# A change to a kernel

A Trainium2 kernel in raw Bass for eight cores. Each change is traced through the code before it is run; then its result is given, and at the end why.

## The inputs

From the reference program:

~~~python
D_MODEL = 1024
BATCH = 4
SEQ = 8192
DEPTH = 1
ATTN_HEADS = 8
HEAD_DIM = 64
ATTN_QK_WIDTH = ATTN_HEADS * 2 * HEAD_DIM
ATTN_V_WIDTH = ATTN_HEADS * 2 * HEAD_DIM
ATTN_WIDTH = ATTN_V_WIDTH
CONV_WIDTH = D_MODEL
CONV_K = 3
N_BRANCHES = 2
NUM_BUCKETS = 32
MAX_DISTANCE = 128
Q_BLOCK = 128
DEEPNORM_ALPHA = (2.0 * DEPTH) ** 0.25
DEEPNORM_BETA = (8.0 * DEPTH) ** -0.25
LN_EPS = 1e-5
RMS_EPS = 1e-5
NEG_INF = -1e30
IN_WIDTHS = [ATTN_QK_WIDTH, ATTN_QK_WIDTH, ATTN_V_WIDTH, ATTN_WIDTH,
             CONV_WIDTH, CONV_WIDTH, CONV_WIDTH, CONV_WIDTH]
IN_SPLITS = [int(s) for s in np.cumsum(IN_WIDTHS)[:-1]]
IN_TOTAL = int(sum(IN_WIDTHS))
kernel_name = "hybrid_diffattn_shortconv_gated_merge"
def setup_inputs(seed: int = 0) -> dict:
    key = jax.random.key(seed)
    ks = jax.random.split(key, 24)
    f32 = jnp.float32
    d = D_MODEL
    x = jax.random.normal(ks[0], (BATCH, SEQ, d), f32)
    c = jax.random.normal(ks[1], (BATCH, d), f32)
    w_ada = jax.random.normal(ks[2], (DEPTH, d, 3 * d), f32) * (d ** -0.5) * 0.1
    b_ada = jax.random.normal(ks[3], (DEPTH, 3 * d), f32) * 0.02
    col_scale = [1.0, 1.0, DEEPNORM_BETA, 1.0, 1.0, 1.0, DEEPNORM_BETA, 1.0]
    pieces = [jax.random.normal(kk, (DEPTH, d, wdt), f32) * (d ** -0.5) * sc
              for kk, wdt, sc in zip(jax.random.split(ks[4], len(IN_WIDTHS)), IN_WIDTHS, col_scale)]
    w_in = jnp.concatenate(pieces, axis=-1)
    lambda_q1 = jax.random.normal(ks[5], (DEPTH, HEAD_DIM), f32) * 0.1
    lambda_k1 = jax.random.normal(ks[6], (DEPTH, HEAD_DIM), f32) * 0.1
    lambda_q2 = jax.random.normal(ks[7], (DEPTH, HEAD_DIM), f32) * 0.1
    lambda_k2 = jax.random.normal(ks[8], (DEPTH, HEAD_DIM), f32) * 0.1
    subln_gain = 1.0 + 0.02 * jax.random.normal(ks[9], (DEPTH, 2 * HEAD_DIM), f32)
    rel_bias = jax.random.normal(ks[10], (NUM_BUCKETS, ATTN_HEADS), f32) * 0.3
    conv_w = jax.random.normal(ks[11], (DEPTH, CONV_K, CONV_WIDTH), f32) * (CONV_K ** -0.5)
    w_branch = jax.random.normal(ks[12], (DEPTH, N_BRANCHES, ATTN_WIDTH, d), f32) * (ATTN_WIDTH ** -0.5) * DEEPNORM_BETA
    w_gate = jax.random.normal(ks[13], (DEPTH, d, N_BRANCHES * d), f32) * (d ** -0.5)
    b_gate = jax.random.normal(ks[14], (DEPTH, N_BRANCHES * d), f32) * 0.1
    w_out = jax.random.normal(ks[15], (DEPTH, d, d), f32) * (d ** -0.5) * DEEPNORM_BETA
    ln_gain = 1.0 + 0.02 * jax.random.normal(ks[16], (DEPTH, d), f32)
    ln_bias = 0.02 * jax.random.normal(ks[17], (DEPTH, d), f32)
    return {"x": x, "c": c, "w_ada": w_ada, "b_ada": b_ada, "w_in": w_in,
            "lambda_q1": lambda_q1, "lambda_k1": lambda_k1, "lambda_q2": lambda_q2, "lambda_k2": lambda_k2,
            "subln_gain": subln_gain, "rel_bias": rel_bias, "conv_w": conv_w, "w_branch": w_branch,
            "w_gate": w_gate, "b_gate": b_gate, "w_out": w_out, "ln_gain": ln_gain, "ln_bias": ln_bias}
~~~

## The kernel

This version passes the check below. Parts that the changes do not touch are left out, as marked.

~~~python
import math
from contextlib import ExitStack
import numpy as np
import concourse.bass as bass
import concourse.mybir as mybir
from concourse.bass_utils import run_bass_kernel_spmd
F32 = mybir.dt.float32
BF16 = mybir.dt.bfloat16
ALU = mybir.AluOpType
AF = mybir.ActivationFunctionType
AX = mybir.AxisListType
D = 1024
S = 8192
NCORES = 8
LN_EPS = 1e-5
RMS_EPS = 1e-5
LAMBDA_INIT = 0.8 - 0.6 * math.exp(0.0)
ALPHA = 2.0 ** 0.25
NF = 512
class _Op:
    __slots__ = ("eng", "fn", "dma", "deps", "need", "sem", "val", "prev", "idx")
class Sched:
    NP = 12
# ... lines 24 to 40 left out
    def family(k):
        return (k if isinstance(k, str) else k[0]).rstrip("0123456789")
    def add(self, eng, fn, reads=(), writes=(), dma=False):
        op = _Op()
        op.eng, op.fn, op.dma = eng, fn, dma
        op.need, op.sem, op.val, op.prev = False, None, None, 0
        op.idx = self.n
        self.n += 1
        cand = []
        wset = set(writes)
        for k in reads:
            if k in wset:
                continue
            w = self.lastw.get(k)
            if w is not None:
                cand.append(w)
        for k in wset:
            w = self.lastw.get(k)
            if w is not None:
                cand.append(w)
            cand.extend(self.readers.get(k, ()))
        for k in list(reads) + list(wset):
            if k in self.touched:
                continue
            self.touched.add(k)
            f = self.family(k)
            self.fam.setdefault(f, []).append(k)
            for g in self.alias.get(f, ()):
                for k2 in self.fam.get(g, ()):
                    w = self.lastw.get(k2)
                    if w is not None:
                        cand.append(w)
                    cand.extend(self.readers.get(k2, ()))
        latest = {}
        deps = []
        seen = set()
        for d in cand:
            if id(d) in seen:
                continue
            seen.add(id(d))
            if d.dma:
                deps.append(d)
                continue
            if d.eng == "pe" and eng == "pe" and not dma:
                continue
            cur = latest.get(d.eng)
            if cur is None or d.idx > cur.idx:
                latest[d.eng] = d
        for d in latest.values():
            d.need = True
            deps.append(d)
        op.deps = deps
        for k in wset:
            self.lastw[k] = op
            self.readers[k] = []
        for k in reads:
            if k not in wset:
                self.readers.setdefault(k, []).append(op)
        self.ops.append(op)
        return op
    def dma(self, eng, out, in_, reads=(), writes=()):
        return self.add(eng, lambda e: e.dma_start(out=out, in_=in_), reads, writes, dma=True)
    def _pool(self, q):
        if q not in self.dpool:
            self.dpool[q] = [self.es.enter_context(self.nc.semaphore(f"d_{q}_{i}")) for i in range(self.NP)]
            self.dval[q] = [0] * self.NP
            self.dcnt[q] = 0
        return self.dpool[q]
    def run(self):
        nc = self.nc
        ops, self.ops = self.ops, []
        for op in ops:
            if op.dma:
# ... lines 114 to 116 left out
                slot = i % self.NP
                op.sem = pool[slot]
                op.prev = self.dval[op.eng][slot]
                self.dval[op.eng][slot] += 16
                op.val = self.dval[op.eng][slot]
            elif op.need:
                if op.eng not in self.sem:
                    self.sem[op.eng] = self.es.enter_context(nc.semaphore(f"s_{op.eng}"))
# ... lines 125 to 132 left out
        def mk(e):
            def body(eng):
                waited = sched.waited.setdefault(e, {})
                for op in by.get(e, ()):
                    w = {}
                    for d in op.deps:
# ... lines 139 to 141 left out
                        if k not in w or w[k][1] < d.val:
                            w[k] = (d.sem, d.val)
                    if op.dma and op.prev > 0:
                        k = id(op.sem)
                        if k not in w or w[k][1] < op.prev:
# ... lines 147 to 156 left out
                if e in sched.dpool:
                    for slot, sem in enumerate(sched.dpool[e]):
                        v = sched.dval[e][slot]
                        k = id(sem)
                        if v > 0 and waited.get(k, 0) < v:
                            eng.wait_ge(sem, v)
                            waited[k] = v
            return body
        with nc.Block() as block:
            block.tensor(mk("pe"))
            block.scalar(mk("act"))
            block.vector(mk("dve"))
            block.gpsimd(mk("pool"))
            block.sync(mk("sp"))
class Mem:
    def __init__(self, nc, sc):
        self.nc, self.sc = nc, sc
        self.cur = 0
        self.dead = []
    class Scope:
        def __init__(self, mem):
            self.mem = mem
        def __enter__(self):
            self.es = ExitStack()
            self.base = self.mem.cur
            self.live = []
            return self
        def __exit__(self, *a):
            self.mem.dead += self.live
            self.mem.cur = self.base
            self.es.close()
        def __call__(self, name, shape, dt=F32):
            m = self.mem
            n = 4 if dt == F32 else 2
            for d in shape[1:]:
                n *= d
# ... lines 193 to 196 left out
            for g, a, b in m.dead:
                if a < hi and lo < b:
                    m.sc.alias.setdefault(f, set()).add(g)
            self.live.append((f, lo, hi))
            return self.es.enter_context(m.nc.sbuf_tensor(name, list(shape), dt))
    def scope(self):
        return Mem.Scope(self)
def MM(out, lhsT, rhs, start=True, stop=True):
    return lambda e: e.matmul(out, lhsT, rhs, start=start, stop=stop)
def TR(out, in_, idn):
    return lambda e: e.transpose(out, in_, idn)
def ACTV(out, in_, func, bias=None, scale=None):
    kw = {}
    if bias is not None:
        kw["bias"] = bias
    if scale is not None:
        kw["scale"] = scale
    return lambda e: e.activation(out, in_, func, **kw)
def TT(out, in0, in1, op):
    return lambda e: e.tensor_tensor(out, in0, in1, op)
def TS(out, in0, s1, s2, op0, op1=None):
    if op1 is None:
        return lambda e: e.tensor_scalar(out, in0, s1, None, op0)
    return lambda e: e.tensor_scalar(out, in0, s1, s2, op0, op1)
def STT(out, in0, scalar, in1, op0, op1):
    return lambda e: e.scalar_tensor_tensor(out, in0, scalar, in1, op0, op1)
def CP(out, in_):
    return lambda e: e.tensor_copy(out, in_)
def MSET(out, v):
    return lambda e: e.memset(out, v)
def build_nc():
    nc = bass.Bass("TRN2", target_bir_lowering=False)
    def din(name, shape, dt=F32):
        return nc.dram_tensor(name, list(shape), dt, kind="ExternalInput").ap()
# ... lines 231 to 253 left out
    out = nc.dram_tensor("out", [4096, D], F32, kind="ExternalOutput").ap()
    skind = "Internal"
    kT_scr = nc.dram_tensor("kT_scr", [8, 128, S], BF16, kind=skind).ap()
    v_scr = nc.dram_tensor("v_scr", [8, 128, 64, 130], BF16, kind=skind).ap()
    qT_scr = nc.dram_tensor("qT_scr", [8, 128, 4096], BF16, kind=skind).ap()
    uT_scr = nc.dram_tensor("uT_scr", [8, 128, 8, 512], BF16, kind=skind).ap()
    o_scr = nc.dram_tensor("o_scr", [4096, D], BF16, kind=skind).ap()
    ya_scr = nc.dram_tensor("ya_scr", [8, 128, 8, 512], BF16, kind=skind).ap()
    yc_scr = nc.dram_tensor("yc_scr", [8, 128, 8, 512], BF16, kind=skind).ap()
    fp_scr_t = nc.dram_tensor("fp_scr", [8, NF], F32, kind=skind)
    fp_scr = fp_scr_t.ap()
    with ExitStack() as es:
        sc = Sched(nc, es)
        mem = Mem(nc, sc)
        PS = [es.enter_context(nc.psum_tensor(f"ps{i}", [128, 1024], F32)) for i in range(4)]
        PSB = [p.bitcast(BF16) for p in PS]
        def bk(i, h=None):
            if h is None:
                return [("ps", i, 0), ("ps", i, 1)]
            return [("ps", i, h)]
        def pv(b, n=512):
            return PS[b[0]][:, b[1] * 512: b[1] * 512 + n]
        psrot = [4]
        def next_bank():
            i = psrot[0] % 8
            psrot[0] += 1
            return (i // 2, i % 2)
        ev = [0]
        def evac(out_ap, in_ap, reads, writes, scale=None, bias=None):
            ev[0] += 1
            if ev[0] % 2 == 0:
                if scale is None:
                    sc.add("dve", CP(out_ap, in_ap), reads=reads, writes=writes)
                elif bias is None:
                    sc.add("dve", TS(out_ap, in_ap, scale, None, ALU.mult), reads=reads, writes=writes)
                else:
                    sc.add("dve", TS(out_ap, in_ap, scale, bias, ALU.mult, ALU.add), reads=reads, writes=writes)
            else:
                if scale is None:
                    sc.add("act", ACTV(out_ap, in_ap, AF.Copy), reads=reads, writes=writes)
                elif bias is None:
                    sc.add("act", ACTV(out_ap, in_ap, AF.Copy, scale=scale), reads=reads, writes=writes)
                else:
                    sc.add("act", ACTV(out_ap, in_ap, AF.Identity, bias=bias, scale=scale), reads=reads, writes=writes)
        def bn(out_ap, in_ap, reads, writes):
            sc.add("dve", lambda e: e.bn_stats(out_ap, in_ap), reads=reads, writes=writes)
        def bna(out_ap, in_ap, reads, writes):
            sc.add("dve", lambda e: e.bn_aggr(out_ap, in_ap), reads=reads, writes=writes)
        def wsrc(w, c0, n=256):
            return w[:, c0:c0 + n].rearrange("(k p) c -> p k c", p=128)
        sp_ = es.enter_context(mem.scope())
        ident_f = sp_("ident_f", [128, 128])
        ident = sp_("ident", [128, 128], BF16)
        mhalf = sp_("mhalf", [128, 16])
        modc = sp_("modc", [128, 16])
        scale1 = sp_("scale1", [128, 8])
        G1 = sp_("G1", [128, D])
        neglam = sp_("neglam", [128, 1])
        gain08 = sp_("gain08", [128, 128])
        uTh = sp_("uTh", [128, 8, 128], BF16)
        hmask = sp_("hmask", [128, 128])
        TPb = sp_("TPb", [128, 8, 4, 64], BF16)
        convw = sp_("convw", [128, 8, 3])
        bgate = sp_("bgate", [128, 16])
        ccol = sp_("ccol", [128, 8])
        QORD = [0, 11, 1, 10, 2, 9, 3, 15, 4, 14, 5, 13, 6, 12, 7, 8]
        UORD = [x_ for y_ in range(8) for x_ in (15 - y_, y_)]
        with mem.scope() as sba:
            wq = sba("wq", [128, 8, 1024], BF16)
            wk = sba("wk", [128, 8, 1024], BF16)
            wv = sba("wv", [128, 8, 1024], BF16)
            uT = [sba(f"uT{i}", [128, 8, 512], BF16) for i in range(2)]
            uo = [sba(f"uo{i}", [128, 8, 512], BF16) for i in range(2)]
            ksb = [sba("ksb0", [128, 8, 512], BF16)]
            xt = [sba(f"xt{i}", [128, 4, D]) for i in range(2)]
            stg = [sba(f"stgA{i}", [128, 8, 256]) for i in range(2)]
            xn = [sba(f"xn{i}", [128, 4, D], BF16) for i in range(2)]
            ksb.append(sba("ksb1", [128, 8, 512], BF16))
            stats = [sba(f"stats{i}", [128, 4, 12]) for i in range(2)]
            mv = [sba(f"mv{i}", [128, 4, 2]) for i in range(2)]
            rstd = [sba(f"rstd{i}", [128, 4]) for i in range(2)]
            sth = sba("sth", [128, 12])
            mvh = sba("mvh", [128, 2])
            rsh = sba("rsh", [128, 1])
            with mem.scope() as sb0:
                crep = sb0("crep", [128, 8, 128])
                prod = sb0("prod", [128, 8, 128])
                bac = sb0("bac", [128, 24])
                lv = sb0("lv", [128, 4, 64])
                lt = sb0("lt", [128, 2, 64])
                ls = sb0("ls", [128, 2])
                le = sb0("le", [128, 2])
                gcol = sb0("gcol", [128, 128])
                rba = sb0("rba", [33, 8])
                aug = sb0("aug", [33, NF])
                nrb = sb0("nrb", [8, 1])
                fps = sb0("fps", [8, NF])
                TPf = sb0("TPf", [128, 8, 2, 64])
                def ld_x(t):
                    s = t % 2
                    sc.dma("sp", xt[s][:], x_kv[t * 512:(t + 1) * 512, :].rearrange("(a p) d -> p a d", p=128),
                           writes=[("xt", s)])
                ring = [uo[0], uo[1], ksb[0], ksb[1]]
                ringk = [[("uo", 0, 0), ("uo", 0, 1)], [("uo", 1, 0), ("uo", 1, 1)],
                         [("ksb", 0, m) for m in range(8)], [("ksb", 1, m) for m in range(8)]]
                ringf = [r.bitcast(F32)[:].rearrange("p k c -> p (k c)") for r in ring]
                def ld_ada(k):
                    sc.dma("sp", ringf[k % 4], w_ada[k * 128:(k + 1) * 128, 0:2048], writes=ringk[k % 4])
                ctr = [0]
                wq_a = ([(wk, "wk", 1024, c0) for c0 in range(0, 1024, 256)]
                        + [(wv, "wv", 2048, c0) for c0 in range(0, 1024, 256)]
                        + [(wq, "wq", 0, c0) for c0 in range(0, 1024, 256)])
                def pump_wa(n):
                    for _ in range(n):
                        if wq_a:
                            dst_, key_, base_, c0_ = wq_a.pop(0)
                            s_ = ctr[0] % 2
                            ctr[0] += 1
                            sc.dma("sp", stg[s_][:], wsrc(w_in, base_ + c0_), writes=[("stgA", s_)])
                            if s_ == 0:
                                sc.add("act", ACTV(dst_[:, :, c0_:c0_ + 256], stg[s_][:], AF.Copy), reads=[("stgA", s_)],
                                       writes=[(key_, c0_ // 256)])
                            else:
                                sc.add("dve", CP(dst_[:, :, c0_:c0_ + 256], stg[s_][:]), reads=[("stgA", s_)],
                                       writes=[(key_, c0_ // 256)])
                sc.dma("sp", crep[:], c_rep, writes=["crep"])
                ld_x(0)
                for k in range(4):
                    ld_ada(k)
                sc.dma("act", ident_f[:], ident_in, writes=["ident_f"])
                sc.dma("act", bac[:], b_ada_col, writes=["bac"])
                sc.dma("act", rba[0:32, :], rel_bias, writes=["rba0"])
                sc.dma("act", nrb[:], rb31, writes=["nrb"])
                sc.dma("act", aug[:], a_aug, writes=["aug"])
                sc.dma("act", lv[:], lamv, writes=["lv"])
                sc.dma("act", gcol[:], gain_rep, writes=["gcol"])
                sc.dma("act", ccol[:], c_col, writes=["ccol"])
                sc.dma("act", hmask[:], halo_mask, writes=["hmask"])
                sc.dma("act", convw[:], conv_col, writes=["convw"])
                sc.dma("act", bgate[:], b_gate_col, writes=["bgate"])
                sc.add("dve", CP(ident[:], ident_f[:]), reads=["ident_f"], writes=["ident"])
                sc.add("dve", MSET(mhalf[:], -0.5), writes=["mhalf"])
                sc.add("dve", MSET(rba[32:33, :], -30000.0), writes=["rba1"])
                sc.add("dve", TS(gain08[:], gcol[:], 1.0 - LAMBDA_INIT, None, ALU.mult), reads=["gcol"], writes=["gain08"])
                sc.add("dve", TS(nrb[:], nrb[:], -1.0, None, ALU.mult), writes=["nrb"])
# ... lines 399 to 401 left out
                sc.add("dve", lambda e: e.reduce_sum(ls[:, 1:2], lt[:, 1, :], AX.X), reads=["lt1"], writes=["ls1"])
                sc.add("act", ACTV(le[:], ls[:], AF.Exp), reads=["ls0", "ls1"], writes=["le"])
                sc.add("dve", STT(neglam[:], le[:, 1:2], -LAMBDA_INIT, le[:, 0:1], ALU.add, ALU.subtract),
                       reads=["le"], writes=["neglam"])
                sc.add("pe", MM(PS[2][0:8, 0:NF], rba[:, :], aug[:, :]), reads=["rba0", "rba1", "aug"], writes=bk(2, 0))
                sc.add("act", ACTV(fps[:], PS[2][0:8, 0:NF], AF.Exp, bias=nrb[:, 0:1]), reads=["nrb"],
                       writes=bk(2, 0) + ["fps"])
                sc.dma("act", fp_scr, fps[:], reads=["fps"], writes=["fp_scr"])
                for hf in range(2):
                    for dl in range(2):
                        sc.dma("act", TPf[64 * hf:64 * hf + 64, :, dl, :],
                               bass.AP(fp_scr_t, hf * 256 + 128 * (1 - dl), [[1, 64], [NF, 8], [1, 64]]),
                               reads=["fp_scr"], writes=[("TPf", hf, dl)])
                def ln_stats(s):
                    for a in range(4):
                        for hh in range(2):
                            bn(stats[s][:, a, hh * 6:(hh + 1) * 6], xt[s][:, a, hh * 512:(hh + 1) * 512],
                               [("xt", s)], [("stats", s, a, hh)])
                        bna(mv[s][:, a, :], stats[s][:, a, :], [("stats", s, a, 0), ("stats", s, a, 1)], [("mv", s, a)])
                    sc.add("dve", TS(rstd[s][:], mv[s][:, :, 1], LN_EPS, None, ALU.add),
                           reads=[("mv", s, a) for a in range(4)], writes=[("rstd", s)])
                    sc.add("pool", TT(rstd[s][:], rstd[s][:], mhalf[:, 0:4], ALU.pow), reads=["mhalf"],
                           writes=[("rstd", s)])
                    for a in range(4):
                        sc.add("dve", TS(xn[s][:, a, :], xt[s][:, a, :], mv[s][:, a, 0:1], rstd[s][:, a:a + 1],
                                         ALU.subtract, ALU.mult),
                               reads=[("xt", s), ("mv", s, a), ("rstd", s)], writes=[("xn", s, a)])
                ln_stats(0)
                for k in range(8):
                    for cb in range(4):
                        sc.add("pe", MM(PS[cb // 2][:, (cb % 2) * 512:(cb % 2 + 1) * 512], crep[:, k, :],
                                        ringf[k % 4][:, cb * 512:(cb + 1) * 512], start=(k == 0), stop=(k == 7)),
                               reads=ringk[k % 4] + ["crep"], writes=bk(cb // 2, cb % 2))
                    if k < 4:
                        ld_ada(k + 4)
                    if k in (0, 1):
                        pump_wa(1)
                for i in range(2):
                    sc.add("dve", TT(prod[:], PS[i][:].rearrange("p (b x) -> p b x", b=8),
                                     bass.AP(ident_f, 0, [[128, 128], [0, 8], [1, 128]]), ALU.mult),
                           reads=["ident_f"], writes=bk(i) + ["prod"])
                    sc.add("dve", (lambda o_, i_: lambda e: e.reduce_sum(o_, i_, AX.X))(modc[:, 8 * i:8 * i + 8], prod[:]),
                           reads=["prod"], writes=[("modc", i)])
                    sc.add("dve", TT(modc[:, 8 * i:8 * i + 8], modc[:, 8 * i:8 * i + 8], bac[:, 8 * i:8 * i + 8], ALU.add),
                           reads=["bac"], writes=[("modc", i)])
                sc.add("dve", TS(scale1[:], modc[:, 8:16], 1.0, None, ALU.add), reads=[("modc", 1)], writes=["scale1"])
                mk_ = [("modc", 0), "scale1"]
                pump_wa(2)
                ld_x(1)
                sc.add("dve", MSET(TPb[:, :, 0, :], 0.0), writes=["TPb0"])
                sc.add("dve", MSET(TPb[:, :, 3, :], 1.0), writes=["TPb3"])
            qsb = sba("qsb", [128, 8, 512], BF16)
            vsb = [sba(f"vsb{i}", [128, 4, 8, 130], BF16) for i in range(2)]
            def ln_uT(s):
                for dmc in range(8):
                    b = next_bank()
                    for a in range(4):
                        sc.add("pe", TR(PSB[b[0]][:, b[1] * 1024 + a * 128: b[1] * 1024 + (a + 1) * 128],
                                        xn[s][:, a, dmc * 128:(dmc + 1) * 128], ident[:]),
                               reads=[("xn", s, a), "ident"], writes=bk(*b))
                    evac(uT[s][:, dmc, :], PSB[b[0]][:, b[1] * 1024: b[1] * 1024 + 512],
                         reads=mk_, writes=bk(*b) + [("uT", s, dmc)],
                         scale=scale1[:, dmc:dmc + 1], bias=modc[:, dmc:dmc + 1])
            KT, VT, QT = [None, None], [None, None], [None, None]
            def load_piece(h, pc):
                hs = h % 2
                sc.dma("sp", QT[hs][:, pc * 1024:(pc + 1) * 1024], qT_scr[h][:, pc * 1024:(pc + 1) * 1024],
                       reads=[("qT_scr", 2 * pc), ("qT_scr", 2 * pc + 1)], writes=[("QT", hs, pc)])
                sc.dma("sp", KT[hs][:, pc * 2048:(pc + 1) * 2048], kT_scr[h][:, pc * 2048:(pc + 1) * 2048],
                       reads=[("kT_scr", t) for t in range(4 * pc, 4 * pc + 4)], writes=[("KT", hs, pc)])
                sc.dma("sp", VT[hs][:, pc * 16:(pc + 1) * 16, :], v_scr[h][:, pc * 16:(pc + 1) * 16, :],
                       reads=[("v_scr", t, a) for t in range(4 * pc, 4 * pc + 4) for a in range(4)],
                       writes=[("VT", hs, pc)])
            def a_tile(t):
                s = t % 2
                j = t // 2
                o = j % 2
                ln_uT(s)
                if t == 0:
                    sc.add("dve", CP(TPb[:, :, 1:3, :], TPf[:, :, :, ::-1]),
                           reads=[("TPf", hf, dl) for hf in range(2) for dl in range(2)], writes=["TPb"])
                    for i in range(2):
                        sc.add("pool", MSET(vsb[i][:, :, :, 128:130], 1.0), writes=[("vsb1", i)])
                if t + 1 < 16:
                    ln_stats((t + 1) % 2)
                if t + 2 < 16:
                    ld_x(t + 2)
                sc.add("pool", CP(uo[o][:, :, s * 256:(s + 1) * 256].rearrange("p k (b x) -> p k b x", b=4),
                                  uT[s][:].rearrange("p k (b x) -> p k b x", b=4)[:, :, :, 0:64]),
                       reads=[("uT", s, d) for d in range(8)], writes=[("uo", o, s)])
                for m in range(8):
                    pump_wa(1)
                    b = next_bank()
                    for k in range(8):
                        sc.add("pe", MM(pv(b), wk[:, k, m * 128:(m + 1) * 128], uT[s][:, k, :],
                                        start=(k == 0), stop=(k == 7)),
                               reads=[("uT", s, k), ("wk", m // 2)], writes=bk(*b))
                    evac(ksb[s][:, m, :], pv(b), reads=[], writes=bk(*b) + [("ksb", s, m)])
                sc.dma("sp", kT_scr[:, :, t * 512:(t + 1) * 512].rearrange("m p n -> p m n"), ksb[s][:],
                       reads=[("ksb", s, m) for m in range(8)], writes=[("kT_scr", t)])
                for a in range(4):
                    for cn in range(2):
                        b = next_bank()
                        for k in range(8):
                            sc.add("pe", MM(pv(b), uT[s][:, k, a * 128:(a + 1) * 128],
                                            wv[:, k, cn * 512:(cn + 1) * 512], start=(k == 0), stop=(k == 7)),
                                   reads=[("uT", s, k), ("wv", 2 * cn), ("wv", 2 * cn + 1)], writes=bk(*b))
                        evac(vsb[s][:, a, cn * 4:(cn + 1) * 4, 0:128], pv(b).rearrange("p (h d) -> p h d", h=4),
                             reads=[], writes=bk(*b) + [("vsb", s, a, cn)])
                    sc.dma("sp", v_scr[:, :, t * 4 + a, :].rearrange("h p d -> p h d"), vsb[s][:, a, :, :],
                           reads=[("vsb", s, a, cn) for cn in range(2)] + [("vsb1", s)], writes=[("v_scr", t, a)])
                if s == 1:
                    uok = [("uo", o, 0), ("uo", o, 1)]
                    sc.dma("sp", uT_scr[j], uo[o][:], reads=uok, writes=[("uT_scr", j)])
                    for m in range(8):
                        pump_wa(1)
                        b = next_bank()
                        for k in range(8):
                            sc.add("pe", MM(pv(b), wq[:, k, m * 128:(m + 1) * 128], uo[o][:, k, :],
                                            start=(k == 0), stop=(k == 7)),
                                   reads=uok + [("wq", m // 2)], writes=bk(*b))
                        evac(qsb[:, m, :], pv(b), reads=[], writes=bk(*b) + [("qsb", m)], scale=0.125)
                    sc.dma("sp", qT_scr[:, :, j * 512:(j + 1) * 512].rearrange("m p n -> p m n"), qsb[:],
                           reads=[("qsb", m) for m in range(8)], writes=[("qT_scr", j)])
            a_tile(0)
            a_tile(1)
            with mem.scope() as sbg:
                gw = [sbg(f"gw{i}", [128, D]) for i in range(2)]
                for k in range(8):
                    i = k % 2
                    sc.dma("sp", gw[i][:], w_ada[k * 128:(k + 1) * 128, 2048:3072], writes=[("gw", i)])
                    a_tile(2 + k)
                    if k == 0:
                        sc.add("dve", TS(G1[:], gw[i][:], ccol[:, k:k + 1], None, ALU.mult),
                               reads=[("gw", i), "ccol"], writes=["G1"])
                    else:
                        sc.add("dve", STT(G1[:], gw[i][:], ccol[:, k:k + 1], G1[:], ALU.mult, ALU.add),
                               reads=[("gw", i), "ccol"], writes=["G1"])
                ones_f = gw[0][:, 0:128]
                sc.add("dve", MSET(ones_f, 1.0), writes=[("gw", 0)])
                sc.dma("sp", gw[1][:], b_ada_g, writes=[("gw", 1)])
                a_tile(10)
                gb = [next_bank() for _ in range(2)]
                for hf in range(2):
                    sc.add("pe", MM(pv(gb[hf]), ones_f, G1[:, hf * 512:(hf + 1) * 512]), reads=["G1", ("gw", 0)],
                           writes=bk(*gb[hf]))
                for hf in range(2):
                    cs = slice(hf * 512, (hf + 1) * 512)
                    sc.add("dve", STT(G1[:, cs], pv(gb[hf]), 1.0, gw[1][:, cs], ALU.add, ALU.add), reads=[("gw", 1)],
                           writes=bk(*gb[hf]) + ["G1"])
            with mem.scope() as sbh:
                xh = sbh("xh", [128, D])
                xhn = sbh("xhn", [128, D], BF16)
                sc.dma("sp", xh[:], x_halo, writes=["xh"])
                a_tile(11)
                for hh in range(2):
                    bn(sth[:, hh * 6:(hh + 1) * 6], xh[:, hh * 512:(hh + 1) * 512], ["xh"], [("sth", hh)])
                bna(mvh[:], sth[:], [("sth", 0), ("sth", 1)], ["mvh"])
                sc.add("dve", TS(rsh[:], mvh[:, 1:2], LN_EPS, None, ALU.add), reads=["mvh"], writes=["rsh"])
                sc.add("pool", TT(rsh[:], rsh[:], mhalf[:, 0:1], ALU.pow), reads=["mhalf"], writes=["rsh"])
                a_tile(12)
                sc.add("dve", TS(xhn[:], xh[:], mvh[:, 0:1], rsh[:, 0:1], ALU.subtract, ALU.mult),
                       reads=["xh", "mvh", "rsh"], writes=["xhn"])
                a_tile(13)
                for dmc in range(8):
                    b = next_bank()
                    sc.add("pe", TR(PSB[b[0]][:, b[1] * 1024: b[1] * 1024 + 128], xhn[:, dmc * 128:(dmc + 1) * 128],
                                    ident[:]),
                           reads=["xhn", "ident"], writes=bk(*b))
                    evac(uTh[:, dmc, :], PSB[b[0]][:, b[1] * 1024: b[1] * 1024 + 128], reads=mk_,
                         writes=bk(*b) + [("uTh", dmc)], scale=scale1[:, dmc:dmc + 1], bias=modc[:, dmc:dmc + 1])
                a_tile(14)
            a_last = a_tile
        s1 = es.enter_context(mem.scope())
        wX = s1("wX", [128, 32768], BF16)
        wXv = wX[:].rearrange("p (k c) -> p k c", k=8)
        uTc = [s1(f"uTc{i}", [128, 8, 512], BF16) for i in range(2)]
        stgW = s1("stgW", [128, 8, 256])
        with mem.scope() as sbb:
            KT[0] = sbb("KT0", [128, S], BF16)
            VT[0] = sbb("VT0", [128, 64, 130], BF16)
            QT[0] = sbb("QT0", [128, 4096], BF16)
            NPB = 7
            PB = [sbb(f"PB{i}", [128, 2, 2, 256], BF16) for i in range(NPB)]
            for fam_, old_ in (("KT", ("xt",)), ("VT", ("xt", "stgA")), ("QT", ("stgA",))):
                assert sc.alias[fam_] == set(old_), (fam_, sc.alias[fam_])
            for pc in range(3):
                load_piece(0, pc)
            a_last(15)
            load_piece(0, 3)
            QT[1] = sbb("QT1", [128, 4096], BF16)
            KT[1] = sbb("KT1", [128, S], BF16)
            VT[1] = sbb("VT1", [128, 64, 130], BF16)
            NE = 4
            RL = [sbb(f"RL{i}", [128, 2, 2]) for i in range(NE)]
            NR = [sbb(f"NR{i}", [128, 2]) for i in range(NE)]
            T2 = [sbb(f"TX{i}", [128, 2, 128]) for i in range(NE)]
            XO = [sbb(f"XO{i}", [128, 2, 128]) for i in range(NE)]
            BS = [sbb(f"BS{i}", [128, 2, 6]) for i in range(NE)]
            MV = [sbb(f"MV{i}", [128, 2, 2]) for i in range(NE)]
            MQ = [sbb(f"MQ{i}", [128, 2]) for i in range(NE)]
            ON = [sbb(f"ON{i}", [128, 2, 128], BF16) for i in range(NE)]
            LAG = 2
            units = []
            post = {}
            strip = 0
            for h in range(8):
                for jj in (QORD if h == 0 else UORD):
                    for u in range(2 * jj + 2):
                        units.append((h, jj, u, strip))
                    last = len(units) - 1
                    for n_, nm in ((2, "x"), (3, "b"), (4, "o")):
                        post.setdefault(last + LAG + n_ - 1, []).append((nm, h, jj, strip))
                    strip += 1
            NU = len(units)
            def stage1(n):
                h, jj, u, st = units[n]
                s = n % 2
                hs = h % 2
                c0 = 128 if u == 2 * jj + 1 else 0
                qs = slice(jj * 256 + c0, (jj + 1) * 256)
                for a in range(2):
                    kb = 2 * u + a
                    for m in range(2):
                        rows = slice(64 * m, 64 * m + 64)
                        sc.add("pe", MM(PS[s][:, m * 512 + a * 256 + c0:m * 512 + a * 256 + 256],
                                        KT[hs][rows, kb * 128:(kb + 1) * 128], QT[hs][rows, qs]),
                               reads=[("KT", hs, kb // 16), ("QT", hs, jj // 4)], writes=bk(s, m))
            def stage2(n):
                h, jj, u, st = units[n]
                s = n % 2
                if jj == 14 and u == 4 and h + 1 < 8:
                    for pc in range(4):
                        load_piece(h + 1, pc)
                p = n % NPB
                pk = [("PB", p)]
                c0 = 128 if u == 2 * jj + 1 else 0
                src = PS[s][:].rearrange("p (m a x) -> p m a x", m=2, a=2)
                dst = PB[p][:].rearrange("p a m x -> p m a x")
                sc.add("act", ACTV(dst[:, :, :, c0:256], src[:, :, :, c0:256], AF.Exp), reads=[], writes=bk(s) + pk)
                tk = ["TPb", "TPb0", "TPb3"]
                if u == 2 * jj - 1:
                    tab = bass.AP(TPb, h * 256 + 128, [[2048, 128], [0, 2], [1, 64]])
                    o_ = PB[p][:, 1, :, 0:64]
                    sc.add("dve", TT(o_, o_, tab, ALU.mult), reads=tk, writes=pk)
                elif u >= 2 * jj:
                    w = 192 if u == 2 * jj else 128
                    tab = bass.AP(TPb, h * 256 + 64, [[2048, 128], [-64, 2], [0, 2], [1, w]])
                    o_ = PB[p][:, :, :, c0:c0 + w]
                    sc.add("dve", TT(o_, o_, tab, ALU.mult), reads=tk, writes=pk)
            def pvmm(n):
                h, jj, u, st = units[n]
                hs, p, e = h % 2, n % NPB, 2 + st % 2
                for c in range(2):
                    if c == 0 and u == 2 * jj + 1:
                        continue
                    for m in range(2):
                        for a in range(2):
                            kb = 2 * u + a
                            sc.add("pe", MM(PS[e][:, c * 512 + m * 129:c * 512 + m * 129 + 129],
                                            PB[p][:, a, m, c * 128:(c + 1) * 128], VT[hs][:, kb, 0:129],
                                            start=(kb == 0 and m == 0), stop=(m == 1 and kb == 4 * jj + 1 + 2 * c)),
                                   reads=[("PB", p), ("VT", hs, kb // 16)], writes=bk(e, c))
            def finish(nm, h, jj, st):
                e = st % NE
                pe_ = 2 + st % 2
                acc = [[PS[pe_][:, c * 512 + m * 129:c * 512 + m * 129 + 129] for m in range(2)] for c in range(2)]
                if nm == "x":
                    dens = bass.AP(PS[pe_], 128, [[1024, 128], [512, 2], [129, 2]])
                    sc.add("dve", (lambda o_, i_: lambda en: en.reciprocal(o_, i_))(RL[e][:], dens),
                           reads=[], writes=bk(pe_) + [("RL", e)])
                    sc.add("dve", TS(NR[e][:], RL[e][:, :, 1], neglam[:, 0:1], None, ALU.mult),
                           reads=[("RL", e), "neglam"], writes=[("NR", e)])
# ... lines 675 to 680 left out
                elif nm == "b":
# ... lines 682 to 686 left out
                    sc.add("dve", STT(MQ[e][:], MQ[e][:], RMS_EPS, MV[e][:, :, 1], ALU.add, ALU.add),
                           reads=[("MV", e, 0), ("MV", e, 1)], writes=[("MQ", e)])
                    sc.add("pool", TT(MQ[e][:], MQ[e][:], mhalf[:, 0:2], ALU.pow), reads=["mhalf"], writes=[("MQ", e)])
                elif nm == "o":
                    for c in range(2):
                        sc.add("dve", STT(ON[e][:, c, :], XO[e][:, c, :], MQ[e][:, c:c + 1], gain08[:], ALU.mult, ALU.mult),
                               reads=[("XO", e, c), ("MQ", e), "gain08"], writes=[("ON", e, c)])
                    sc.dma("sp", o_scr[jj * 256:(jj + 1) * 256, h * 128:(h + 1) * 128].rearrange("(c p) d -> p c d", c=2),
                           ON[e][:], reads=[("ON", e, 0), ("ON", e, 1)], writes=[("o_scr", jj // 2, h, jj % 2)])
            xq = list(range(16))
            def x_cast(i):
                sc.add("dve", CP(wXv[:, :, i * 256:(i + 1) * 256], stgW[:]), reads=["stgW"], writes=[("wX", i)])
            def x_load(i):
                sc.dma("sp", stgW[:], wsrc(w_in, 4096 + i * 256), writes=["stgW"])
            def ld_u(j):
                sc.dma("sp", uTc[j % 2][:], uT_scr[j], reads=[("uT_scr", j)], writes=[("uTc", j % 2)])
            stage1(0)
            stage1(1)
            for n in range(NU + LAG + 12):
# ... lines 706 to 711 left out
                for f_ in post.get(n, []):
                    finish(*f_)
                if n >= 200 and (n - 200) % 100 == 0 and (n - 200) // 100 <= 16:
                    i = (n - 200) // 100
                    if i > 0:
# ... lines 717 to 726 left out
        def mm8(b, w3, wkey, rhs_list, rkeys, n=512):
            for k in range(8):
                sc.add("pe", MM(pv(b, n), w3(k), rhs_list[k], start=(k == 0), stop=(k == 7)),
                       reads=rkeys + [wkey], writes=bk(*b))
        def wxc(c0):
            return (lambda k: wXv[:, k, c0:c0 + 128]), ("wX", c0 // 256)
        y_blocks = [(wza[:, :, i * 256:(i + 1) * 256], ("wza", i), w_in, 3072 + i * 256) for i in range(4)]
        srcs = [(w_gate, 0), (w_gate, 1024), (w_branch[0], 0), (w_branch[1], 0)]
# ... lines 735 to 737 left out
        def ld_o(j):
            sc.dma("sp", oT[:], o_scr[j * 512:(j + 1) * 512, :].rearrange("(a p) c -> p a c", p=128),
                   reads=[("o_scr", j, h, o) for h in range(8) for o in range(2)], writes=["oT"])
        with mem.scope() as sx:
# ... lines 742 to 750 left out
            def halo(cb):
                b1 = next_bank()
                mm8(b1, *wxc(1024 + cb * 128), hl, hk, n=128)
                b2 = next_bank()
                mm8(b2, *wxc(2048 + cb * 128), hl, hk, n=128)
                sc.add("dve", TT(vh[:, cb, :], pv(b1, 128), hmask[:], ALU.mult), reads=["hmask"],
                       writes=bk(*b1) + [("vh", cb)])
                sc.add("dve", TT(vh[:, cb, :], pv(b2, 128), vh[:, cb, :], ALU.mult), reads=[],
                       writes=bk(*b2) + [("vh", cb)])
            tc_ = 0
            for j in range(8):
# ... lines 762 to 764 left out
                for cb in range(8):
                    i = tc_ % 2
                    if tc_ % 4 == 2:
# ... lines 768 to 771 left out
                        if q < len(y_blocks):
                            _, _, w_, c_ = y_blocks[q]
                            sc.dma("sp", stgW[:], wsrc(w_, c_), writes=["stgW"])
                    tc_ += 1
                    if j == 0:
# ... lines 777 to 784 left out
                    mm8(bZ, *wxc(3072 + cb * 128), ul, ukeys)
                    sc.add("act", ACTV(Csb[i][:], pv(bC), AF.Copy), reads=[], writes=bk(*bC) + [("Csb", i)])
                    sc.add("act", ACTV(sz[i][:], pv(bZ), AF.Silu), reads=[], writes=bk(*bZ) + [("sz", i)])
                    t3 = tt[i][:].rearrange("p (c x) -> p c x", c=8)
                    sc.add("dve", TT(vv[i][:, :, 2:66], pv(bX).rearrange("p (c x) -> p c x", c=8),
                                     Csb[i][:].rearrange("p (c x) -> p c x", c=8), ALU.mult), reads=[("Csb", i)],
                           writes=bk(*bX) + [("vv", i)])
                    sc.add("pool", CP(vv[i][:, :, 0:2], vh[:, cb, 16 * j:16 * j + 16].rearrange("p (c x) -> p c x", c=8)),
                           reads=[("vh", cb)], writes=[("vv1", i)])
                    rk = [("vv", i), ("vv1", i), "convw"]
# ... lines 795 to 800 left out
                    sc.add("dve", TT(t2[i][:], pv(bB), tt[i][:], ALU.mult), reads=[("tt", i)],
                           writes=bk(*bB) + [("tz", i)])
                    sc.add("pool", TT(yc[s][:, cb, :], t2[i][:], sz[i][:], ALU.mult), reads=[("tz", i), ("sz", i)],
                           writes=[("ycx", s, cb)])
                sc.dma("sp", yc_scr[j], yc[s][:], reads=[("ycx", s, cb) for cb in range(8)], writes=[("yc_scr", j)])
                ld_u((j + 2) % 8)
                if j == 6:
# ... lines 808 to 820 left out
        with mem.scope() as sy:
# ... lines 822 to 840 left out
            def z_load():
                if nld[0] < len(z_blocks):
                    q = nld[0]
                    nld[0] += 1
                    sc.dma("sp", stgs[q % 3], wsrc(z_blocks[q][2], z_blocks[q][3]), writes=[stgk[q % 3]])
            def z_cast():
                if ncs[0] < len(z_blocks):
# ... lines 848 to 858 left out
            def ld_c(j):
                sc.dma("sp", yc[:], yc_scr[j], reads=[("yc_scr", j)], writes=["ycy"])
# ... lines 861 to 947 left out
def _bucket(n):
    if n < 16:
        return n
    v = np.log(np.float32(n) / np.float32(16.0)) / np.float32(math.log(128 / 16)) * np.float32(16.0)
    return min(16 + int(np.float32(v)), 31)
# ... lines 953 to 991 left out
    for core in range(NCORES):
# ... lines 993 to 1014 left out
def out_rows(core):
    return np.arange(S).reshape(64, 2, 64)[:, core % 2].reshape(-1)
_NC_CACHE = {}
def kernel(**inputs):
    if "nc" not in _NC_CACHE:
        _NC_CACHE["nc"] = build_nc()
    nc = _NC_CACHE["nc"]
    maps = make_in_maps(inputs)
    res = run_bass_kernel_spmd(nc, maps, core_ids=list(range(NCORES)))
    outp = np.empty((4, S, D), np.float32)
    for core in range(NCORES):
        b, half = core // 2, core % 2
        o = np.asarray(res.results[core]["out"]).reshape(64, 64, D)
        outp[b].reshape(64, 2, 64, D)[:, half] = o
    return outp
~~~

## The check

Each version is built for the chip and then run in the instruction-level simulator with its race detector on. The run must end, and the outputs must be finite and agree with the reference within bounds. A version can fail by a data race, a semaphore race, a deadlock, NaN or inf, wrong values, a read of memory that it has not written, or a refusal by the build. The simulator fills memory that was never written with NaN and refuses most reads of bytes that still belong to an earlier tile. The race detector takes semaphore waits and drains, with what follows from them, as order. Queue order serves between TensorE's matmuls and transposes, except in the row-tile case below; on another engine it does not order a compute instruction's write after an earlier compute instruction's read, whatever the distance. It also counts as data races, when nothing orders them, two engines on one PSUM bank and 32-partition quadrant, reads included; two matmuls from different row tiles of one tiling mode into one bank and quadrant; and two Pool instructions in which different Q7 cores both read or both write the same 16 partitions, the cores being counted from each operand's start partition. A wait on an engine's compute instruction covers its earlier compute instructions. Most reads of SBUF or PSUM bytes last written under another tensor's name are refused, padding included.

## Change 1, to the kernel above

~~~diff
--- before.py
+++ after.py
@@ -316,7 +316,7 @@
         convw = sp_("convw", [128, 8, 3])
         bgate = sp_("bgate", [128, 16])
         ccol = sp_("ccol", [128, 8])
-        QORD = [0, 11, 1, 10, 2, 9, 3, 15, 4, 14, 5, 13, 6, 12, 7, 8]
+        QORD = [0, 11, 1, 10, 15, 2, 14, 3, 13, 9, 12, 8, 4, 7, 5, 6]
         UORD = [x_ for y_ in range(8) for x_ in (15 - y_, y_)]
         with mem.scope() as sba:
             wq = sba("wq", [128, 8, 1024], BF16)
@@ -462,11 +462,15 @@
                     evac(uT[s][:, dmc, :], PSB[b[0]][:, b[1] * 1024: b[1] * 1024 + 512],
                          reads=mk_, writes=bk(*b) + [("uT", s, dmc)],
                          scale=scale1[:, dmc:dmc + 1], bias=modc[:, dmc:dmc + 1])
-            KT, VT, QT = [None, None], [None, None], [None, None]
+            KT, VT, QZ = [None, None], [None, None], [None]
+            def load_q(h, pc):
+                for m in range(2):
+                    rows = slice(64 * m, 64 * m + 64)
+                    sc.dma("sp", QZ[0][rows, 4 * pc:4 * pc + 4, m, :],
+                           qT_scr[h][rows, pc * 1024:(pc + 1) * 1024].rearrange("p (j x) -> p j x", j=4),
+                           reads=[("qT_scr", 2 * pc), ("qT_scr", 2 * pc + 1)], writes=[("QZ", pc, m)])
             def load_piece(h, pc):
                 hs = h % 2
-                sc.dma("sp", QT[hs][:, pc * 1024:(pc + 1) * 1024], qT_scr[h][:, pc * 1024:(pc + 1) * 1024],
-                       reads=[("qT_scr", 2 * pc), ("qT_scr", 2 * pc + 1)], writes=[("QT", hs, pc)])
                 sc.dma("sp", KT[hs][:, pc * 2048:(pc + 1) * 2048], kT_scr[h][:, pc * 2048:(pc + 1) * 2048],
                        reads=[("kT_scr", t) for t in range(4 * pc, 4 * pc + 4)], writes=[("KT", hs, pc)])
                 sc.dma("sp", VT[hs][:, pc * 16:(pc + 1) * 16, :], v_scr[h][:, pc * 16:(pc + 1) * 16, :],
@@ -580,16 +584,19 @@
         with mem.scope() as sbb:
             KT[0] = sbb("KT0", [128, S], BF16)
             VT[0] = sbb("VT0", [128, 64, 130], BF16)
-            QT[0] = sbb("QT0", [128, 4096], BF16)
+            QZ[0] = sbb("QZ", [128, 16, 2, 256], BF16)
             NPB = 7
             PB = [sbb(f"PB{i}", [128, 2, 2, 256], BF16) for i in range(NPB)]
-            for fam_, old_ in (("KT", ("xt",)), ("VT", ("xt", "stgA")), ("QT", ("stgA",))):
+            for fam_, old_ in (("KT", ("xt",)), ("VT", ("xt", "stgA")), ("QZ", ("stgA", "xn"))):
                 assert sc.alias[fam_] == set(old_), (fam_, sc.alias[fam_])
+            for m in range(2):
+                sc.add("pool", MSET(QZ[0][64 * m:64 * m + 64, :, 1 - m, :], 0.0), writes=[("QZz", m)])
             for pc in range(3):
+                load_q(0, pc)
                 load_piece(0, pc)
             a_last(15)
+            load_q(0, 3)
             load_piece(0, 3)
-            QT[1] = sbb("QT1", [128, 4096], BF16)
             KT[1] = sbb("KT1", [128, S], BF16)
             VT[1] = sbb("VT1", [128, 64, 130], BF16)
             NE = 4
@@ -619,26 +626,34 @@
                 s = n % 2
                 hs = h % 2
                 c0 = 128 if u == 2 * jj + 1 else 0
-                qs = slice(jj * 256 + c0, (jj + 1) * 256)
                 for a in range(2):
                     kb = 2 * u + a
-                    for m in range(2):
-                        rows = slice(64 * m, 64 * m + 64)
-                        sc.add("pe", MM(PS[s][:, m * 512 + a * 256 + c0:m * 512 + a * 256 + 256],
-                                        KT[hs][rows, kb * 128:(kb + 1) * 128], QT[hs][rows, qs]),
-                               reads=[("KT", hs, kb // 16), ("QT", hs, jj // 4)], writes=bk(s, m))
+                    sc.add("pe", MM(PS[s][:, a * 512:(a + 1) * 512].rearrange("p (m x) -> p m x", m=2)[:, :, c0:256],
+                                    KT[hs][:, kb * 128:(kb + 1) * 128], QZ[0][:, jj, :, c0:256]),
+                           reads=[("KT", hs, kb // 16), ("QZ", jj // 4, 0), ("QZ", jj // 4, 1), ("QZz", 0), ("QZz", 1)],
+                           writes=bk(s, a))
             def stage2(n):
                 h, jj, u, st = units[n]
                 s = n % 2
                 if jj == 14 and u == 4 and h + 1 < 8:
                     for pc in range(4):
                         load_piece(h + 1, pc)
+                if h + 1 < 8 and (jj, u) == ((8, 2) if h == 0 else (10, 2)):
+                    load_q(h + 1, 3)
+                    load_q(h + 1, 0)
+                if h > 0 and jj == 15 and u == 6:
+                    load_q(h, 2)
+                    load_q(h, 1)
                 p = n % NPB
                 pk = [("PB", p)]
                 c0 = 128 if u == 2 * jj + 1 else 0
-                src = PS[s][:].rearrange("p (m a x) -> p m a x", m=2, a=2)
-                dst = PB[p][:].rearrange("p a m x -> p m a x")
-                sc.add("act", ACTV(dst[:, :, :, c0:256], src[:, :, :, c0:256], AF.Exp), reads=[], writes=bk(s) + pk)
+                src = PS[s][:].rearrange("p (a m x) -> p a m x", m=2, a=2)
+                if c0 == 0:
+                    sc.add("act", ACTV(PB[p][:].rearrange("p a m x -> p (a m x)"), PS[s][:], AF.Exp), reads=[],
+                           writes=bk(s) + pk)
+                else:
+                    sc.add("act", ACTV(PB[p][:, :, :, c0:256], src[:, :, :, c0:256], AF.Exp), reads=[],
+                           writes=bk(s) + pk)
                 tk = ["TPb", "TPb0", "TPb3"]
                 if u == 2 * jj - 1:
                     tab = bass.AP(TPb, h * 256 + 128, [[2048, 128], [0, 2], [1, 64]])
~~~

### Trace

1. Hunks in order.
- `QORD`: new strip order for head 0.
- `QT` becomes one buffer `QZ`; new `load_q` issues two SP DMAs, keys `("QZ", pc, m)`; `load_piece` loses its Q load.
- `QZ[0]` is `[128,16,2,256]` bf16; alias assert changed; two Pool memsets, keys `("QZz", m)`; `load_q(0, pc)` calls; `QT1` removed.
- `stage1`: one 128-row matmul per `a`, bank `bk(s, a)`.
- `stage2`: `load_q` triggers; Exp reads layout `(a m x)`.

2. Does the assert hold? Bytes per partition from the common base of `sba` and `s1`. `sba`: wq, wk, wv 0–49152; uT to 65536; uo to 81920; ksb0 to 90112; xt to 122880; stgA to 139264; xn0 to 147456; xn1 to 155648; ksb1 to 163840. `s1`: wX to 65536, uTc to 81920, stgW to 90112. KT0 90112–106496 (xt). VT0, 16640 bytes, 106496–123136 (xt, stgA), agreeing with the passing assert. QZ, 16384 bytes: 123136–139520, covering stgA and the first 256 bytes of xn0. The set `("stgA", "xn")` matches. The rounding lines of `__call__` are left out. Total space: 8192 bytes added, 8192 removed with `QT1`.

3. Who uses xn0's first 256 bytes, and when? `a_last(15)` has s=1: `ln_uT(1)` reads xn1; `t + 1 < 16` is false, so there is no `ln_stats`. xn0 is written by `ln_stats(0)` in `a_tile(13)` on DVE and last read by the PE transposes of `ln_uT(0)` in `a_tile(14)`. Nothing recorded after the memsets touches xn0. The overlap is QZ bytes 16128–16383 per partition: jj=15, m=1, x=128..255 (offset 15·1024+512+256=16128).

4. Who writes that overlap? `MSET(QZ[0][64*m:64*m+64, :, 1-m, :])` at m=0 writes partitions 0–63, slot 1, all jj, so it covers those bytes. `load_q(0,3)` at m=1 writes partitions 64–127 of them.

5. Are the memsets ordered after the old users? `add` collects alias dependencies through `f = self.family(k)` and `self.alias.get(f, ())`. The key is `("QZz", m)`; `family` strips only trailing digits, giving "QZz". The alias table entry belongs to the tensor family "QZ", as the assert's `sc.alias["QZ"]` shows; no tensor is named "QZz". The keys are fresh, with no last writer and no readers, and `reads` is empty. Both memsets therefore have `deps = []` and carry no wait. The `load_q` DMAs use family "QZ" and, at first touch, wait on the writers and readers of all stgA and xn keys, so those are closed.

6. Does an earlier Pool wait cover the memsets anyway? The Pool queue before them ends as follows.
- `a_tile(13)`: pow on `rstd[0]` (waits DVE add), then `CP(uo…, uT[1])`.
- `a_tile(14)`: `ln_uT(0)` is recorded, then `ln_stats(1)` with Pool pow on `rstd[1]`, then the Pool `CP(uo[o]…, uT[0])` with `reads=[("uT", s, d) for d in range(8)]`.
That copy waits on the latest ACT and the latest DVE evacuation of `uT[0]`; `evac` alternates, so both appear. Each evacuation has `writes=bk(*b)` and waits on its bank's last transpose. The dmc=7 evacuation thus follows the a=3, dmc=7 transpose, and a wait on an engine's compute instruction covers its earlier compute instructions. All PE reads of xn0 complete before the Pool copy starts, and the memsets are issued after that wait on the same queue. The DVE writes of xn0 precede the transposes through `("xn", s, a)`. This closes xn0.

7. stgA: 12 blocks in `wq_a`; two pumped in the k loop, two by `pump_wa(2)`, eight in `a_tile(0)`. The last casts (ACT from stg0, DVE from stg1) are recorded in tile 0, each waiting on its DMA. The Pool waits of step 6 on tile-14 ACT and DVE instructions cover them. Closed by the same wait.

8. Pool neighbours. The two memsets write partitions 0–63 slot 1 and 64–127 slot 0: disjoint partitions. The preceding Pool copy touches uT and uo, and the following ones (tile 15's copy) touch uT[1], uo[1]; no QZ bytes are shared. Memset versus `load_q`: the DMA writes rows 64m.., slot m; the memset rows 64m.., slot 1−m. Bytes are disjoint, and together they cover all four quarters of QZ under its own name before `stage1` reads, whose `reads` list all four keys.

9. PB moved by 8192 bytes: PB0 starts at 139520, 2048 bytes each, ending 153856: xn0 and xn1. xn1 is read by `a_last(15)`, recorded before the first PB write in `stage2`, whose first touch uses family "PB" and waits on xn readers. KT1 153856–170240, VT1 after it; their first touch comes at head 0, jj=14, through their own families. `qsb` and `vsb` are dead entries once `sba` exits. `a_last(15)` is already recorded then.

10. Arithmetic. Output column (m, x) is the sum over 128 rows of K times QZ[:, jj, m, x]; rows of the other half are zero, so it equals the old 64-row product. The other half's K is finite projection output. QZ[rows, 4pc+j, m, x] holds column pc·1024+j·256+x = jj·256+x. PSUM layout is (a, m, x), equal to PB's `[2,2,256]` (a, m, x). For c0=0, 512 columns in bank a. For c0=128 the output is [128,2,128] with step 256 inside one bank; `start=True` clears bits only and overwrites; ACT reads just `c0:256`. All `stage1` matmuls use full rows, so no row-tile conflict arises between them. Whether the builder accepts this 3-D output and moving operand, the Trainium skill does not say outright; its PSUM page describes strided matmul outputs as working.

11. Single-buffer reloads are ordered by keys, so correctness depends on record order. The main loop lines are partly left out; the prologue `stage1(0)`, `stage1(1)` indicates stage1 is recorded about two units ahead of stage2.
Head 0 order: 0,11,1,10,15,2,14,3,13,9,12,8,4,7,5,6, a full permutation. Trigger (8,2): group 3 (12–15) ended at 12 and group 0 (0–3) at 3, both earlier. `load_q(1,3)` and `load_q(1,0)` overwrite finished groups. Remaining strips 8, 4, 7, 5, 6 use groups 2 and 1, intact.

12. Heads 1–7, `UORD` = 15,0,14,1,13,2,12,3,11,4,10,5,9,6,8,7. The head opens at jj=15 (32 units) with group 3 loaded. At (15,6), `load_q(h,2)` and `load_q(h,1)` follow the previous head's last stage1 and precede jj=11. Trigger (10,2): 12 and 3 are done; remaining 10,5,9,6,8,7 use groups 2, 1. For h=7 no prefetch occurs. Each reload waits on the PE readers of its key; `("QZ", pc, m)` writes order the later matmuls. Every wait points at an earlier-recorded op, so no cycle forms.

13. K/V prefetch at (14,4) now comes at position 7 of head 0; slot 1 has no earlier readers. Head 0's jj=15 reads `("KT",0,3)` after `load_piece(0,3)`, recorded before `stage1(0)`. Short adjacent strips: the opening 0,11,1,10 is unchanged, then 2 (6 units), 3 (8 units) lie between long strips; the "x" finish at last+3 precedes reuse of accumulator `2 + st % 2` two strips on, since each intervening strip has at least 4 units as before. The head boundary 5,6,15 is long.

14. Weighing. The riskiest new access is the m=0 memset over xn0 and stgA, which has no wait of its own; it is ordered by the Pool copy's `reads=[("uT", s, d) for d in range(8)]` in `a_tile(14)`. The reload schedule and layouts agree. The residual risk is a refusal of the strided matmul operands. The forecast is a pass.

Verdict before the run: it passes the check (chance of passing: 77 in 100).

### Result

The version failed with a data race.

~~~text
RaceCondition: Serialization hazard (Pool instruction with Q7 core 4 writing SBUF partitions 64-79 then Pool instruction with Q7 core 0 writing SBUF partitions 64-79): the earlier instruction is Pool instruction #38 and engine Pool is only synchronized with Pool instructions through #36 when the current instruction issues; two Q7 cores both reading, or both writing, the same 16 SBUF partitions at the same time can corrupt data and hang the Pool engine (seen on trn2 hardware). Make the Pool engine wait for the earlier instruction's completion before it issues the current one.
Earlier instruction:
I-49446 :  PL TensorCopy out=[dt.bfloat16@uo1_set:[[4096, 128], [512, 8], [1, 256]]] in=[dt.bfloat16@uT0_set:[[4096, 128], [128, 32], [1, 64]]] 
Current instruction:
I-49448 :  PL Memset out=[dt.bfloat16@QZ_set+524288:[[8192, 64], [512, 16], [1, 256]]] mode=Const constant=0  update:S[s_pool]++1
~~~

## Trying a fix

The message names two Pool instructions: the earlier is #38, the TensorCopy from uT0 to uo1 over 128 partitions; the current one is the QZ Memset over 64. Cores are counted from each operand's start partition. In `a_tile(14)` the `CP(uo[o]...)` starts at partition 0, so core 4 writes 64-79; the m=1 memset starts at `64 * m` = 64, so core 0 writes 64-79. Its key `("QZz", 1)` gives it no dependency, and Pool is synchronized only through #36. Step 8 compared bytes, but the hazard needs no shared byte. The added `sc.add("pool", MSET(QZ[0]...))` line set it off. A repair must separate the Q7 cores on both sides, since tile 15's 128-partition copy follows too. Issuing both memsets on DVE does both; a wait before the memset would leave the later copy exposed.

~~~diff
--- before.py
+++ after.py
@@ -591,5 +591,5 @@
                 assert sc.alias[fam_] == set(old_), (fam_, sc.alias[fam_])
             for m in range(2):
-                sc.add("pool", MSET(QZ[0][64 * m:64 * m + 64, :, 1 - m, :], 0.0), writes=[("QZz", m)])
+                sc.add("dve", MSET(QZ[0][64 * m:64 * m + 64, :, 1 - m, :], 0.0), writes=[("QZz", m)])
             for pc in range(3):
                 load_q(0, pc)
~~~

No Pool instruction then starts at partition 64 here, so neither uo copy has a conflicting neighbour. The new risk is DVE order over stgA and xn0, as `QZz` carries no alias wait. Tile 14's DVE evacuations wait on matmuls queued after the last xn0 transposes, and PE waited on the casts from stgA, so old uses are covered. `stage1` still waits through `QZz`. A later fault in the reload schedule or strided matmul remains possible; a pass is likelier. Chance of passing: 84 in 100.

The patched version passed the check.

The pass confirms that no unordered Q7 pair is left and that `stage1` may wait on DVE through `("QZz", m)`; the patched version was not run on a chip. The patch cures the fault: the added Pool writes are gone, at the price of two memsets on DVE's queue. "A repair must separate the Q7 cores" is too strong: completion waits on both sides, or one 128-partition memset from partition 0, ordered before the `load_q` DMAs, should also do; neither was run.

## Why change 1 failed

The deciding rule is the check's: different Q7 cores, counted from each operand's start partition, may not both read, or both write, the same 16 partitions unordered, whichever tensors they belong to; here both write. Before the change the printed Pool instructions all start at partition 0, so their cores match. The Trainium skill's "GPSIMD Engine Reference" agrees that consecutive Pool instructions are no barrier between cores; the message says that the overlap can corrupt data and hang the Pool engine, as seen on trn2 hardware.

The trace in hindsight. Step 8 went wrong: "Pool copy touches uT and uo" and "no QZ bytes are shared" assume that Pool neighbours conflict only through shared bytes, and partitions were compared only between the two memsets. Step 5 had already found `deps = []`, and step 6's cover was a wait before the copy starts, not on its completion. For the old users of `xn0` and `stgA` no alias wait was needed in the check: the patched version keeps the key `("QZz", m)`, with the memsets on DVE, and passes.

Step 14 therefore named the wrong memset: the risk lay at m=1, not m=0. Step 13's "each intervening strip has at least 4 units" holds for head 0 only; in `UORD`, jj=0 between 15 and 14 has 2 units. That order is unchanged and is not the reported fault. Step 9's "already recorded then" holds only for the first touch of `KT1` and `VT1`: `sba` itself exits before `a_last(15)` is recorded. This is not the reported fault either.

To carry over. When a change adds or moves a Pool instruction, or drops a wait between two, count the cores of each operand from its start partition and compare them, reads with reads and writes with writes, with the other Pool instructions over the same partitions, even on unrelated tensors. Where the cores differ, look for a wait on the earlier instruction's completion.
